# A change to a kernel

A Trainium2 kernel in Tile. Each change is traced through the code before it is run; then its result is given, and at the end why.

## The inputs

From the reference program:

~~~python
D_MODEL = 1024
BATCH = 1
SEQ = 1024
DEPTH = 2
GRID_W = 64
CTX_LEN = 256
EPS = 1e-6
POOL_WINDOWS = (2, 4, 8, 16)
POOL_GROUPS = len(POOL_WINDOWS)
POOL_GROUP_DIM = D_MODEL // 8
POOL_WIDTH = POOL_GROUPS * POOL_GROUP_DIM
SGU_HEADS = 4
SGU_HEAD_DIM = D_MODEL // 8
SGU_WIDTH = SGU_HEADS * SGU_HEAD_DIM
CHUNK = 128
AB_IN = 2 * POOL_WIDTH + 3 * SGU_WIDTH
AB_MIX = POOL_WIDTH + SGU_WIDTH
FNET_HEADS = 4
FNET_HEAD_DIM = D_MODEL // 8
FNET_WIDTH = FNET_HEADS * FNET_HEAD_DIM
MLA_HEADS = 8
QK_NOPE = 64
QK_ROPE = 32
V_DIM = 64
Q_LORA = D_MODEL // 4
KV_LORA = D_MODEL // 8
MLA_WIDTH = MLA_HEADS * V_DIM
CD_IN = 2 * FNET_WIDTH + Q_LORA + KV_LORA + QK_ROPE + MLA_WIDTH
CD_MIX = FNET_WIDTH + MLA_WIDTH
ROPE_AXIS = QK_ROPE // 2
ROPE_BASE = 10000.0
Q_BLOCK = 128
ALPHA = (2 * DEPTH) ** 0.25
BETA = (8 * DEPTH) ** -0.25
N_EVEN = (DEPTH + 1) // 2
N_ODD = DEPTH // 2
kernel_name = "hybrid_pool_sgu_fnet_mla_diffusion_block"
~~~

## The kernel

This version passes the check below. Parts that the changes do not touch are left out, as marked.

~~~python
import math
from contextlib import ExitStack
import numpy as np
import concourse.bass as bass
import concourse.tile as tile
from concourse import mybir
from concourse.masks import make_identity
F32 = mybir.dt.float32
F32R = mybir.dt.float32r
AF = mybir.ActivationFunctionType
ALU = mybir.AluOpType
AX = mybir.AxisListType
PSUM = bass.MemoryType.PSUM
DRAM = bass.MemoryType.DRAM
P = 128
D = 1024
S = 1024
C = 256
T = S + C
NT = T // P
NL = S // P
KT = D // P
EPS = 1e-6
ALPHA = 4 ** 0.25
WINDOWS = (2, 4, 8, 16)
HEADS = 8
ROPE = 32
NOPE = 64
VD = 64
DK = NOPE + ROPE
SCALE = DK ** -0.5
GRID_W = 64
R_C, R_CC, R_PS, R_G0, R_B0, R_BM0, R_BM1, R_QN, R_KN, R_ALL = 0, 8, 16, 20, 28, 36, 60, 84, 86, 87
def _f(ap):
    return ap.bitcast(F32)
def hybrid_block(tc, A):
    nc = tc.nc
    ctx = ExitStack()
    with ctx:
        _body(nc, tc, A, ctx)
def _body(nc, tc, A, ctx):
    def pool(name, bufs=1, side=None, space=None, stack=ctx):
        kw = {}
        if side:
            kw["side"] = side
        if space is not None:
            kw["space"] = space
        return stack.enter_context(tc.tile_pool(name=name, bufs=bufs, **kw))
    psums, st_ps = [], [ExitStack()]
    psums.append(pool("psum", space=PSUM, stack=st_ps[0]))
    def next_psum(name):
        st_ps[0].close()
        st_ps[0] = ctx.enter_context(ExitStack())
        psums.append(pool(name, space=PSUM, stack=st_ps[0]))
    con = pool("con")
    TR = (0, 5, 3, 5)
    def ps_mm(name, shape=(P, 512)):
        return psums[-1].tile(list(shape), F32, tag="mm", name=name, bufs=3)
    def ps_tr(name, shape=(P, 512)):
        return psums[-1].tile(list(shape), F32, tag="tr", name=name, bufs=TR[len(psums)])
    wp = pool("wp", bufs=2)
    keep = pool("keep")
    dram = pool("dram", space=DRAM)
    xn_d = dram.tile([S, D], F32, name="xn_d")
    ident = con.tile([P, P], F32, name="ident")
    make_identity(nc, ident)
    cols = con.tile([P, R_ALL], F32, name="cols")
    gate1_d = dram.tile([1, D], F32, name="gate1_d")
    def slot(pl, k, shape, dt, name):
        return pl.tile(shape, dt, tag=f"s{k}", name=name)
    def split(dH, dL, src, h="v", l="p"):
        if h == "v":
            nc.vector.tensor_copy(dH, src)
        else:
            nc.scalar.copy(dH, src)
        if l == "p":
            nc.gpsimd.tensor_sub(dL, src, _f(dH))
        else:
            nc.vector.tensor_sub(dL, src, _f(dH))
    class Weights:
        def __init__(self):
            self.order, self.state = [], {}
        def add(self, name, src, nk, n, dst=None, eng=None):
            self.order.append(name)
            self.state[name] = dict(src=src, nk=nk, n=n, dst=dst, eng=eng, todo=None)
        def fetch(self, name, lag=0.0, step=3.0, dst=None):
            w = self.state[name]
            if w["todo"] is not None:
                return
            nk, n = w["nk"], w["n"]
            if dst is None:
                h = wp.tile([P, 2048], F32R, tag="wH", name="wH_" + name)
                l = wp.tile([P, 2048], F32R, tag="wL", name="wL_" + name)
            else:
                h, l = dst
            h = h[:, :nk * n].rearrange("p (k n) -> p k n", k=nk)
            l = l[:, :nk * n].rearrange("p (k n) -> p k n", k=nk)
            w["hl"], w["todo"] = (h, l), []
            per = max(1, min(nk, 1024 // n))
            eng = w["eng"] or ("v", "p")
            for i, k0 in enumerate(range(0, nk, per)):
                kk = min(per, nk - k0)
                def step_fn(i=i, k0=k0, kk=kk):
                    split(h[:, k0:k0 + kk, :], l[:, k0:k0 + kk, :], w["raw"][i], eng[0], eng[1])
                def dma_fn(i=i, k0=k0, kk=kk):
                    raw = wp.tile([P, 1024], F32, tag="raw", name=f"raw_{name}_{k0}", bufs=3)
                    rv = raw[:, :kk * n].rearrange("p (k n) -> p k n", k=kk)
                    nc.sync.dma_start(out=rv, in_=w["src"][:, k0:k0 + kk, :])
                    w.setdefault("raw", {})[i] = rv
                w["todo"].append([dma_fn, step_fn, 0])
            for i, it in enumerate(w["todo"]):
                if i < 2:
                    self._go(it, 1)
                defer(lag + i * step, lambda it=it, i=i: (self._go(it, 2), i + 2 < len(w["todo"]) and
                                                         self._go(w["todo"][i + 2], 1)))
        @staticmethod
        def _go(it, upto):
            while it[2] < upto:
                it[it[2]]()
                it[2] += 1
        def use(self, name, ahead=True, lag=4.0, step=3.0):
            self.fetch(name)
            for it in self.state[name]["todo"]:
                self._go(it, 2)
            i = self.order.index(name)
            if ahead and i + 1 < len(self.order):
                self.fetch(self.order[i + 1], lag, step)
            return self.state[name]["hl"]
    W = Weights()
    def w_cols(w, c0, n):
        return w[:, c0:c0 + n].rearrange("(k p) n -> p k n", p=P)
    clock = [0.0]
    queue = []
    busy = [False]
    def defer(dt, fn):
        queue.append((clock[0] + dt, fn))
        queue.sort(key=lambda q: q[0])
    def tick(upto=None):
        if busy[0]:
            return
        busy[0] = True
        while queue and queue[0][0] <= (clock[0] if upto is None else upto):
            queue.pop(0)[1]()
        busy[0] = False
    def flush():
        tick(1e18)
    def spread(fns, dt, lag=0.0):
        for i, fn in enumerate(fns):
            defer(lag + i * dt, fn)
    def mm3(out, terms):
        width = 1
        for d_ in out.shape[1:]:
            width *= d_
        n = 3 * len(terms)
        i = 0
        for aH, aL, bH, bL in terms:
            for a, b in ((aH, bH), (aH, bL), (aL, bH)):
                nc.tensor.matmul(out, lhsT=a, rhs=b, start=(i == 0), stop=(i == n - 1))
                i += 1
            clock[0] += 3 * max(0.107, width * 0.000422)
            if i < n:
                tick()
    def rsqrt(sp, v, n, name, bias=EPS):
        s = sp.tile([P, n], F32, tag="rs_s", name="rs_s" + name, bufs=2)
        e = sp.tile([P, n], F32, tag="rs_e", name="rs_e" + name, bufs=2)
        r = sp.tile([P, n], F32, tag="rs_r", name="rs_r" + name, bufs=2)
        t = sp.tile([P, n], F32, tag="rs_t", name="rs_t" + name, bufs=2)
        nc.vector.tensor_scalar(e, v, 1.0, bias, op0=ALU.mult, op1=ALU.add)
        nc.scalar.activation(s, e, AF.Sqrt)
        nc.vector.reciprocal(r, s)
        nc.vector.tensor_mul(t, r, r)
        nc.vector.tensor_mul(t, t, e)
# ... lines 173 to 177 left out
    rows = ld.tile([R_ALL, P], F32, name="rows")
# ... lines 179 to 186 left out
    ones = hp.tile([P, P], F32, name="ones")
    nc.gpsimd.memset(ones, 1.0)
    tb = hp.tile([P, 8], F32, name="tb")
    scv = hp.tile([P, 2, KT], F32, name="scv")
    mod0 = hp.tile([P, 16, 2], F32, name="mod0")
    mod1 = hp.tile([P, 16, 2], F32, name="mod1")
# ... lines 193 to 207 left out
    mrow = ld.tile([2, 2048], F32, name="mrow")
# ... lines 209 to 216 left out
    def build_block(xs, sc_of, sh_of, hl, name):
        def step(kp):
            pt = ps_tr(f"pt{name}_{kp}", (P, 2, 256))
            for kk in range(2):
                for i in range(2):
                    k = 2 * kp + kk
                    nc.tensor.transpose(pt[:, kk, i * P:(i + 1) * P], xs[i][:, k * P:(k + 1) * P], ident)
            clock[0] += 0.44
            h32 = hp.tile([P, 2, 256], F32, tag="h32", name=f"h32{name}_{kp}", bufs=2)
            for kk in range(2):
                k = 2 * kp + kk
                nc.scalar.activation(h32[:, kk, :], pt[:, kk, :], AF.Identity, bias=sh_of(k), scale=sc_of(k))
            split(hl[:, 0, 2 * kp:2 * kp + 2, :], hl[:, 1, 2 * kp:2 * kp + 2, :], h32, "v", "p" if kp % 2 else "v")
# ... lines 230 to 241 left out
        hl = slot(keep if b in (0, 1) else var, b, [P, 2, KT, 256], F32R, f"h0_{b}")
        cnd = 0 if b < 4 else 1
        steps.append(build_block(xs, lambda k, cnd=cnd: mod0[:, 8 + k, cnd:cnd + 1],
                                 lambda k, cnd=cnd: mod0[:, k, cnd:cnd + 1], hl, f"a{b}"))
# ... lines 246 to 253 left out
    Y = [s_.rearrange("p (t k c) -> p t k c", t=4, k=KT) for s_ in S567]
    spare = S567[2][:, 2048:4096]
    gate0 = spare.rearrange("p (a d) -> p a d", a=2)
    def y_of(seg, k):
        return Y[seg][:, 0:(4 if seg < 2 else 2), k, :]
    SEG = ((0, 512), (512, 512), (1024, 256))
    def t_group(wh, wl, hs, evac, segs=(0, 1, 2)):
        for sg in segs:
            n = SEG[sg][1]
            for j in range(2):
                ps = ps_mm("ps_mm")
                for bb in range(n // 256):
                    h = hs[2 * sg + bb]
                    mm3(ps[:, bb * 256:(bb + 1) * 256],
                        [(wh[:, k, j * P:(j + 1) * P], wl[:, k, j * P:(j + 1) * P], h[:, 0, k, :], h[:, 1, k, :])
                         for k in range(KT)])
                evac(sg, j, ps[:, :n])
                tick()
# ... lines 272 to 276 left out
    def aux(src, nk, n, h, l, name):
        raw = wp.tile([P, 1024], F32, tag="raw", name="raw_" + name, bufs=3)
        rv = raw[:, :nk * n].rearrange("p (k n) -> p k n", k=nk)
        nc.sync.dma_start(out=rv, in_=src)
        split(h, l, raw[:, :nk * n], "v", "p")
    def weighted(w, c0, cnds, acc, name, done):
        def step(k):
            raw = wp.tile([P, 1024], F32, tag="raw", name=f"rawm{name}{k}", bufs=3)
            nc.sync.dma_start(out=raw, in_=w[k * P:(k + 1) * P, c0:c0 + 1024])
            def add():
                for i, cn in enumerate(cnds):
                    s = scv[:, cn, k:k + 1]
                    for q in range(2):
# ... lines 290 to 295 left out
                        else:
                            tmp = hp.tile([P, 512], F32, tag="h32", name="tmp", bufs=2)
# ... lines 298 to 303 left out
    def gate_rows(b, cnds, dst, name):
        def done(acc):
            out = dst
            if out is None:
                out = wp.tile([P, 1024], F32, tag="raw", name="gate1", bufs=3).rearrange("p (a d) -> p a d", a=1)
            br = wp.tile([P, D], F32, tag="raw", name="br" + name, bufs=3)
# ... lines 310 to 320 left out
    def mod_cols(q):
        def done(acc):
            ps = ps_tr("ps_t1", (P, 8, 2))
            def one(i, j):
                nc.tensor.matmul(ps[:, j, i:i + 1], lhsT=acc(i, slice(j * P, (j + 1) * P)), rhs=ones[:, 0:1],
                                 start=True, stop=True)
                clock[0] += 0.21
            spread([lambda i=i, j=j: one(i, j) for i in range(2) for j in range(8)] + [lambda: mod_add(q, ps)], 1.4)
        return done
    def mod_add(q, ps):
        m = mod1[:, q * 8:(q + 1) * 8, :]
        for c2 in range(2):
            nc.vector.tensor_add(m[:, :, c2], ps[:, :, c2], cols[:, R_BM1 + 8 * q:R_BM1 + 8 * q + 8])
        if q == 1:
            fold()
    def fold():
        nc.vector.tensor_scalar(mod1[:, 8:16, :], mod1[:, 8:16, :], 1.0, 1.0, op0=ALU.mult, op1=ALU.add)
        for c2 in range(2):
            nc.vector.tensor_mul(tb, mod1[:, 8:16, c2], cols[:, R_B0:R_B0 + 8])
            nc.vector.tensor_add(mod1[:, 0:8, c2], mod1[:, 0:8, c2], tb)
            nc.vector.tensor_mul(mod1[:, 8:16, c2], mod1[:, 8:16, c2], cols[:, R_G0:R_G0 + 8])
    def acc_in(slab):
        def acc(i, c):
            h, o = c.start // 512, c.start % 512
            a0 = (2 * i + h) * D + 512 + o
            return slab[:, a0:a0 + c.stop - c.start]
        return acc
# ... lines 348 to 353 left out
    pwH = pp.tile([P, 4 * P], F32R, name="pwH")
    pwL = pp.tile([P, 4 * P], F32R, name="pwL")
    ec = pp.tile([P, 4, 32], F32, name="ec")
    nc.gpsimd.dma_start(out=ec, in_=A["edge"].partition_broadcast(P))
    PADW = 8 + S + 8 + C + 8
    OFF = (8, 8 + 512, 8 + S + 8)
    half_done = set()
    def pool_sums(g, a):
        cur, m = a, 0
        for lv in range(g + 1):
            nx = pp.tile([P, PADW], F32, tag="S", name=f"S{g}{lv}", bufs=2)
# ... lines 365 to 370 left out
        for q, e0 in enumerate((8, S, 8 + S + 8, 8 + S + C)):
            nc.gpsimd.tensor_mul(cur[:, e0:e0 + 8], cur[:, e0:e0 + 8], ec[:, g, q * 8:(q + 1) * 8])
        return cur
    def pool_diff(g, a, cur, sg):
        n, o = SEG[sg][1], OFF[sg]
        d32 = spare[:, PADW:PADW + 512]
        dH = pp.tile([P, 512], F32R, tag="dH", name="dH")
        dL = pp.tile([P, 512], F32R, tag="dL", name="dL")
        nc.vector.scalar_tensor_tensor(d32[:, :n], cur[:, o:o + n], 1.0 / WINDOWS[g], a[:, o:o + n],
                                       op0=ALU.mult, op1=ALU.subtract)
        split(dH[:, :n], dL[:, :n], d32[:, :n], "s", "v")
        defer(4.0, lambda: pool_mix(g, sg, dH, dL))
    def pool_mix(g, sg, dH, dL):
        n = SEG[sg][1]
        ps = ps_tr("ps_p")
        mm3(ps[:, :n], [(pwH[:, g * P:(g + 1) * P], pwL[:, g * P:(g + 1) * P], dH[:, :n], dL[:, :n])])
        y, pv, sc = y_of(sg, g), ps[:, :n].rearrange("p (t c) -> p t c", c=P), cols[:, R_PS + g:R_PS + g + 1]
        if (sg, g) in half_done:
            nc.vector.scalar_tensor_tensor(y, pv, sc, y, op0=ALU.mult, op1=ALU.mult)
        else:
            nc.scalar.activation(y, pv, AF.Copy, scale=sc)
        half_done.add((sg, g))
    def pool_group(g, a, lag, step):
        cur = pool_sums(g, a)
        spread([lambda sg=sg: pool_diff(g, a, cur, sg) for sg in range(3)], step, lag)
    for ch in (1, 0):
# ... lines 397 to 399 left out
        pads = [pp.tile([P, PADW], F32, tag="pad", name=f"pad{ch}"), spare[:, 0:PADW]]
        for pd in pads:
            for a0 in (0, 8 + S, PADW - 8):
                nc.gpsimd.memset(pd[:, a0:a0 + 8], 0.0)
        def ev_a(sg, j, ps, pads=pads):
            nc.scalar.copy(pads[j][:, OFF[sg]:OFF[sg] + SEG[sg][1]], ps)
        t_group(wh, wl, h0, ev_a)
# ... lines 407 to 409 left out
        def ev_ga(sg, j, ps, ch=ch):
            g = 2 * ch + j
            y, pv, n = y_of(sg, g), ps.rearrange("p (t c) -> p t c", c=P), SEG[sg][1]
            if (sg, g) in half_done:
                sl = hp.tile([P, 512], F32, tag="h32", name="slg", bufs=2)[:, :n]
                nc.scalar.activation(sl, ps, AF.Silu)
                nc.vector.tensor_mul(y, sl.rearrange("p (t c) -> p t c", c=P), y)
            else:
                nc.scalar.activation(y, pv, AF.Silu)
            half_done.add((sg, g))
# ... lines 420 to 424 left out
    wsH = sv.tile([P, 4 * P], F32R, name="wsH")
    wsL = sv.tile([P, 4 * P], F32R, name="wsL")
    bsb = sv.tile([P, 4, P], F32, name="bsb")
    aux(A["ab_sgu_wT"], 4, P, wsH, wsL, "ws")
    nc.gpsimd.dma_start(out=bsb, in_=A["ab_sgu_b"].partition_broadcast(P))
    def v_norm(ch, t, vr):
        mv = sv.tile([P, 4, 2], F32, tag="mv", name="mv", bufs=2)
        for j in range(4):
            bs = sv.tile([P, 6], F32, tag="bs", name="bs", bufs=4)
# ... lines 434 to 436 left out
        vH = sv.tile([P, 512], F32R, tag="vH", name="vH", bufs=3)
        vL = sv.tile([P, 512], F32R, tag="vL", name="vL", bufs=3)
# ... lines 439 to 444 left out
    def v_gate(ch, t, vH, vL):
        pf = ps_tr("pf", (P, 2, P))
        for j in range(2):
            hd = 2 * ch + j
            mm3(pf[:, j, :], [(vH[:, j * P:(j + 1) * P], vL[:, j * P:(j + 1) * P],
                               wsH[:, hd * P:(hd + 1) * P], wsL[:, hd * P:(hd + 1) * P])])
        nc.vector.tensor_add(Y[t // 4][:, t % 4, 4 + 2 * ch:6 + 2 * ch, :], pf, bsb[:, 2 * ch:2 * ch + 2, :])
    for ch in range(2):
        wh, wl = W.use(f"v{ch}")
        for t in range(NT):
# ... lines 455 to 458 left out
            if t % 2 == 0:
                vr = hp.tile([P, 512], F32, tag="h32", name="vr", bufs=2)
# ... lines 461 to 464 left out
    for ch in range(2):
        wh, wl = W.use(f"u{ch}")
        def ev_u(sg, j, ps, ch=ch):
            y = y_of(sg, 4 + 2 * ch + j)
            nc.vector.tensor_mul(y, ps.rearrange("p (t c) -> p t c", c=P), y)
        t_group(wh, wl, h0, ev_u)
    for ch in range(2):
        wh, wl = W.use(f"gb{ch}")
        def ev_g(sg, j, ps, ch=ch):
            y = y_of(sg, 4 + 2 * ch + j)
            sl = hp.tile([P, 512], F32, tag="h32", name="sl", bufs=2)
            n = SEG[sg][1]
            nc.scalar.activation(sl[:, :n], ps, AF.Silu)
            nc.vector.tensor_mul(y, sl[:, :n].rearrange("p (t c) -> p t c", c=P), y)
# ... lines 479 to 503 left out
    def y_split(t):
        yhl = lp.tile([P, 2, KT, P], F32R, tag="yhl", name=f"yhl{t}", bufs=2)
        split(yhl[:, 0], yhl[:, 1], Y[t // 4][:, t % 4], "v", "p" if t else "v")
        return yhl
    def y_mm(ps, yhl, n):
        wh, wl = wo[n]
        mm3(ps[:, (n % 2) * 256:(n % 2 + 1) * 256],
            [(yhl[:, 0, k, :], yhl[:, 1, k, :], wh[:, k, :], wl[:, k, :]) for k in range(KT)])
    def residual(r, bs, ps, q, gate, res):
        c = slice(q * 512, (q + 1) * 512)
        nc.vector.tensor_mul(r[:, c], ps, gate[:, c])
        nc.vector.scalar_tensor_tensor(r[:, c], res[:, c], ALPHA, r[:, c], op0=ALU.mult, op1=ALU.add)
        nc.vector.bn_stats(bs[:, q, :], r[:, c])
    def row_norm(sp, r, bs, name):
        mv = sp.tile([P, 2], F32, tag="mv", name="mv" + name, bufs=2)
        nc.vector.bn_aggr(mv, bs.rearrange("p a b -> p (a b)"))
        rs = rsqrt(sp, mv[:, 1:2], 1, name)
        nb = sp.tile([P, 1], F32, tag="nb", name="nb" + name, bufs=2)
        nc.vector.tensor_scalar(nb, mv[:, 0:1], rs, -1.0, op0=ALU.mult, op1=ALU.mult)
        return rs, nb
# ... lines 524 to 526 left out
        nc.scalar.activation(r, r, AF.Identity, bias=nb, scale=rs)
# ... lines 528 to 540 left out
    for t in range(NT):
# ... lines 542 to 556 left out
        xt = wp.tile([P, D], F32, tag="raw", name=f"xr{t}", bufs=3)
        nc.sync.dma_start(out=xt, in_=src)
        r = S567[t // 4][:, (t % 4) * D:(t % 4 + 1) * D]
        bs = lp.tile([P, 2, 6], F32, tag="bs", name=f"bs{t}", bufs=2)
# ... lines 561 to 577 left out
    cH = slot(keep, 0, [P, 2 * S + T], F32R, "cH")
    keep2 = pool("keep2", stack=st_k)
    cL = keep2.tile([P, 2 * S + T], F32R, name="cL")
    krn = keep2.tile([P, NT, ROPE], F32, name="krn")
    st_lq, st4 = ExitStack(), ExitStack()
    lq = pool("lq", stack=st_lq)
    def c_post(t, ps, ss):
        lat = t < NL
        rs = rsqrt(lq, ss, 2, "q")
        z = lq.tile([P, 384], F32, tag="z", name="z", bufs=2)
        if lat:
            nc.vector.tensor_scalar(z[:, 0:256], ps[:, 0:256], rs[:, 0:1], None, op0=ALU.mult)
        nc.vector.tensor_scalar(z[:, 256:384], ps[:, 256:384], rs[:, 1:2], None, op0=ALU.mult)
        nc.vector.tensor_copy(krn[:, t, :], ps[:, 384:416])
        defer(2.0, lambda: c_turn(t, z))
    def c_turn(t, z):
        lat = t < NL
        js = range(0 if lat else 2, 3)
        pt = ps_tr("pt_c", (P, 3, P))
# ... lines 597 to 599 left out
        zt = lq.tile([P, 3, P], F32, tag="zt", name="zt", bufs=2)
# ... lines 601 to 608 left out
    for t in range(NT):
# ... lines 610 to 613 left out
        ps = ps_mm("ps_c")
        mm3(ps[:, c0:416], [(h[:, 0, k, o:o + P], h[:, 1, k, o:o + P], halves[k // 4][0][:, k % 4, c0:416],
                             halves[k // 4][1][:, k % 4, c0:416]) for k in range(KT)])
        ss = lq.tile([P, 2], F32, tag="ss", name="ss", bufs=2)
        sq = lq.tile([P, 256], F32, tag="sq", name="sq", bufs=1)
# ... lines 619 to 625 left out
    def rope_k():
        ktab = lq.tile([P, 2, NL, ROPE], F32, name="ktab")
        nc.gpsimd.dma_start(out=ktab, in_=A["ropeN"])
        t1 = lq.tile([P, NL, ROPE], F32, name="t1")
        t2 = lq.tile([P, NL, ROPE], F32, name="t2")
        nc.vector.tensor_mul(t1, krn[:, 0:NL, :], ktab[:, 0])
        for ax in range(2):
            for hf in range(2):
                d0, s0 = ax * 16 + hf * 8, ax * 16 + (1 - hf) * 8
                nc.vector.tensor_mul(t2[:, :, d0:d0 + 8], krn[:, 0:NL, s0:s0 + 8], ktab[:, 1, :, d0:d0 + 8])
        nc.vector.tensor_add(krn[:, 0:NL, :], t1, t2)
    defer(6.0, rope_k)
    acc1 = lq.tile([P, D], F32, name="acc1")
    spread(weighted(wm1, 2048, (0,), lambda i, c: acc1[:, c], "g1", gate_rows(A["cd_b_mod"], (0,), None, "g1")), 3.8, 1.0)
    X = slot(var, 7, [P, NL, 512], F32, "X")
# ... lines 641 to 656 left out
    def fold_x(hd, dst):
        c = slice(hd * P, (hd + 1) * P)
        xm = fp.tile([P, 1024], F32, tag="xm", name="xm")
        xpp = fp.tile([P, 4, P], F32, tag="xpp", name="xpp")
        m3 = xm.rearrange("p (t c) -> p t c", c=P)
        nc.gpsimd.tensor_sub(m3[:, 0:4], X[:, 0:4, c], X[:, 4:8, c])
        nc.gpsimd.tensor_add(xpp, X[:, 0:4, c], X[:, 4:8, c])
        nc.gpsimd.tensor_add(m3[:, 4:6], xpp[:, 0:2], xpp[:, 2:4])
        nc.gpsimd.tensor_sub(m3[:, 6:8], xpp[:, 0:2], xpp[:, 2:4])
        split(dst[:, 0], dst[:, 1], xm, "s", "p")
        xh_of[hd] = dst
    defer(8.0, lambda: fold_x(0, fp.tile([P, 2, 1024], F32R, name="xh0")))
    for dst, nm in ((fg, "fg"), (dg, "dg")):
        for ch in range(2):
            wh, wl = W.use(f"{nm}{ch}")
            def ev_s(sg, j, ps, dst=dst, ch=ch):
                nc.scalar.activation(dst[:, 2 * ch + j, sg * 512:(sg + 1) * 512], ps, AF.Silu)
            t_group(wh, wl, h1, ev_s, (0, 1))
    flush()
    k1H, k1L = W.use("k1", lag=0.0, step=0.0)
    k2H, k2L = W.use("k2", ahead=False)
    YT = [slot(var, 2 + pr, [P, 2, 2, S], F32R, f"YT{pr}") for pr in range(2)]
    xs4 = slot(var, 4, [P, 2, 2, 1024], F32R, "xs4")
    uv = slot(var, 5, [P, 2, 2, 1024], F32R, "uv")
    def stage1(hd):
        xh = xh_of[hd]
        def xt_(hl, i):
            return xh[:, hl, i * P:(i + 1) * P]
        po = ps_mm("po")
        mm3(po, [(xt_(0, i), xt_(1, i), k1H[:, i, :], k1L[:, i, :]) for i in range(4)])
        pe = ps_mm("pe")
        mm3(pe[:, 0:256], [(xt_(0, 4 + i), xt_(1, 4 + i), k2H[:, i, :], k2L[:, i, :]) for i in range(2)])
        mm3(pe[:, 256:512], [(xt_(0, 6 + i), xt_(1, 6 + i), k2H[:, 2 + i, :], k2L[:, 2 + i, :]) for i in range(2)])
        uvh = uv[:, hd % 2]
        po3 = po.rearrange("p (v n) -> p v n", v=2)
# ... lines 692 to 695 left out
        u5 = fp.tile([P, 2], F32, tag="u5", name="u5", bufs=2)
        for e in range(2):
            nc.vector.tensor_copy(u5[:, e:e + 1], pe[:, 128:129])
        nc.scalar.copy(odd[0], po3)
        nc.vector.tensor_sub(odd[1], po3, _f(odd[0]))
        nc.scalar.copy(even[0], pe4)
        for v in range(2):
            nc.vector.tensor_sub(even[1][:, v], pe4[:, v], _f(even[0][:, v]))
        for i in range(2):
            nc.vector.tensor_scalar(uvh[:, i, 768:769], u5[:, 0:1], 0.0, 0.0, op0=ALU.mult, op1=ALU.mult)
        u5r = fp.tile([P, 2, 2], F32R, tag="u5r", name="u5r", bufs=2)
        split(u5r[:, 0, :], u5r[:, 1, :], u5, "v", "v")
        return uvh, u5r
    def stage2(hd, uvh, u5r):
        cs = lambda hl, v: (k2H, k2L)[hl][:, 4, v * P:(v + 1) * P]
        pP = ps_tr("pP")
        pQ = ps_tr("pQ")
        p5 = ps_tr("p5", (P, 2))
        mm3(pQ, [(cs(0, 1), cs(1, 1), uvh[:, 0, 512:1024], uvh[:, 1, 512:1024])])
        mm3(pP, [(cs(0, 0), cs(1, 0), uvh[:, 0, 0:512], uvh[:, 1, 0:512])])
        mm3(p5, [(cs(0, 0), cs(1, 0), u5r[:, 0, :], u5r[:, 1, :])])
        qs = fp.tile([P, 512], F32, tag="xpp", name="qs")
        nc.scalar.copy(qs, pQ)
        y = fp.tile([P, S], F32, tag="xm", name="y")
        nc.vector.tensor_sub(y[:, 1:512:2], pP[:, 0:256], qs[:, 0:256])
        nc.vector.tensor_add(y[:, 1023:512:-2], pP[:, 0:256], qs[:, 0:256])
        nc.vector.tensor_sub(y[:, 0:512:4], pP[:, 256:384], qs[:, 256:384])
        nc.vector.tensor_add(y[:, 1020:512:-4], pP[:, 257:384], qs[:, 257:384])
        nc.vector.tensor_sub(y[:, 2:512:4], pP[:, 384:512], qs[:, 384:512])
        nc.vector.tensor_add(y[:, 1022:512:-4], pP[:, 384:512], qs[:, 384:512])
        nc.vector.tensor_copy(y[:, 512:513], p5[:, 0:1])
        yt = YT[hd // 2]
        split(yt[:, hd % 2, 0], yt[:, hd % 2, 1], y, "s", "p")
    fold_x(1, xs4[:, 1])
    mid = {}
    for hd in range(5):
# ... lines 732 to 738 left out
    for ot in range(4):
        for q in range(2):
            ps = ps_mm("ps_y")
            s = slice(q * 512, (q + 1) * 512)
            mm3(ps, [(fwH[:, i, ot * P:(ot + 1) * P], fwL[:, i, ot * P:(ot + 1) * P],
                      YT[i // 2][:, i % 2, 0, s], YT[i // 2][:, i % 2, 1, s]) for i in range(4)])
            nc.vector.tensor_mul(fg[:, ot, s], ps, fg[:, ot, s])
# ... lines 746 to 750 left out
    st5 = ExitStack()
    ap_ = pool("ap", side="right", stack=st5)
    wqH, wqL = W.use("wq", lag=0.0, step=0.0)
    wkH, wkL = W.use("wk", ahead=False)
    kT = [ap_.tile([DK, 2, T], F32R, name=f"kT{i}") for i in range(2)]
    tab = ap_.tile([P, S], F32, name="tab")
    nc.gpsimd.dma_start(out=tab[NOPE:DK], in_=A["ropeT"][:, 0, :])
    nc.gpsimd.dma_start(out=tab[DK:P], in_=A["ropeT"][:, 1, :])
    krp = [ap_.tile([P, 256], F32, tag=f"{nm}", name="krp", bufs=1) for nm in ("o", "qsw")]
    ckH = cH[:, 2 * S:2 * S + T]
    ckL = cL[:, 2 * S:2 * S + T]
    for i in range(2):
        nc.vector.memset(krp[i][:, 0:DK], 0.0)
    for t in range(NT):
        nc.vector.tensor_copy(krp[t % 2][:, NOPE:DK], krn[:, t, :])
        pt = ps_tr("pt_k")
        nc.tensor.transpose(pt[:DK, :P], krp[t % 2][:, 0:DK], ident)
        s = slice(t * P, (t + 1) * P)
        for i in range(2):
            nc.scalar.copy(kT[i][NOPE:DK, 0, s], pt[NOPE:DK, :P])
        nc.vector.tensor_sub(kT[0][NOPE:DK, 1, s], pt[NOPE:DK, :P], _f(kT[0][NOPE:DK, 0, s]))
        nc.vector.tensor_sub(kT[1][NOPE:DK, 1, s], pt[NOPE:DK, :P], _f(kT[1][NOPE:DK, 0, s]))
    qT_of, V_of, P_of, mx_of = {}, {}, {}, {}
    def k_piece(hd, sg):
        a0, n = SEG[sg]
        pk = ps_tr("pk")
        cw = slice(hd * NOPE, (hd + 1) * NOPE)
        mm3(pk[0:NOPE, :n], [(wkH[:, 0, cw], wkL[:, 0, cw], ckH[:, a0:a0 + n], ckL[:, a0:a0 + n])])
        kt = kT[hd % 2]
        nc.scalar.copy(kt[0:NOPE, 0, a0:a0 + n], pk[0:NOPE, :n])
        nc.vector.tensor_sub(kt[0:NOPE, 1, a0:a0 + n], pk[0:NOPE, :n], _f(kt[0:NOPE, 0, a0:a0 + n]))
    def q_piece(hd, qq):
        if hd not in qT_of:
            qT_of[hd] = ap_.tile([DK, 2, S], F32R, tag="qT", name=f"qT{hd}", bufs=2)
        qT = qT_of[hd]
        s = slice(qq * 256, (qq + 1) * 256)
        pq = ps_tr("pq")[:, 0:256]
        cw = slice(hd * P, (hd + 1) * P)
        mm3(pq, [(wqH[:, k, cw], wqL[:, k, cw], cH[:, k * S + qq * 256:k * S + qq * 256 + 256],
                  cL[:, k * S + qq * 256:k * S + qq * 256 + 256]) for k in range(2)])
        q32 = ap_.tile([P, 256], F32, tag="q32", name="q32", bufs=1)
        qs = ap_.tile([P, 256], F32, tag="qsw", name="qsw", bufs=1)
        nc.scalar.activation(q32, pq, AF.Copy, scale=SCALE)
        nc.vector.tensor_mul(qs[NOPE:DK], q32[DK:P], tab[DK:P, s])
        nc.gpsimd.tensor_mul(q32[NOPE:DK], q32[NOPE:DK], tab[NOPE:DK, s])
        nc.gpsimd.tensor_add(q32[NOPE:DK], q32[NOPE:DK], qs[NOPE:DK])
        split(qT[:, 0, s], qT[:, 1, s], q32[0:DK], "s", "p")
    def v_piece(pr, t):
        if pr not in V_of:
            V_of[pr] = ap_.tile([P, NT, 2, 2, VD], F32R, tag="V", name=f"V{pr}", bufs=2)
        V = V_of[pr]
        pv = ps_tr("pv")[:, 0:P]
        ts_ = slice(t * P, (t + 1) * P)
        cw = slice(512 + pr * P, 512 + (pr + 1) * P)
        mm3(pv, [(ckH[:, ts_], ckL[:, ts_], wkH[:, 0, cw], wkL[:, 0, cw])])
        pv3 = pv.rearrange("p (h d) -> p h d", d=VD)
        nc.scalar.copy(V[:, t, :, 0, :], pv3)
        nc.vector.tensor_sub(V[:, t, :, 1, :], pv3, _f(V[:, t, :, 0, :]))
    def s_piece(i, j):
        hd, qt = i // NL, i % NL
        qT, kt = qT_of[hd], kT[hd % 2]
        k0, n = SEG[j]
        qs_ = slice(qt * P, (qt + 1) * P)
        if j == 0:
            mx_of[i] = ap_.tile([P, 10], F32, tag="mx", name="mx", bufs=4), []
        mx, sc = mx_of[i]
        if j < 2:
            sc.append(psums[-1].tile([P, 512 + 512 * j], F32, tag=f"s{j}", name=f"s{j}", bufs=2 - j))
        ps = sc[0][:, :] if j == 0 else sc[1][:, (j - 1) * 512:(j - 1) * 512 + n]
        mm3(ps, [(qT[:, 0, qs_], qT[:, 1, qs_], kt[:, 0, k0:k0 + n], kt[:, 1, k0:k0 + n])])
        if j == 0:
            nc.vector.tensor_reduce(out=mx[:, 0:1], in_=ps, axis=AX.X, op=ALU.max)
        if j < 2:
            return
        nc.vector.tensor_reduce(out=mx[:, 1:2], in_=sc[1][:, 0:768], axis=AX.X, op=ALU.max)
        nc.vector.tensor_reduce(out=mx[:, 3:4], in_=mx[:, 0:2], axis=AX.X, op=ALU.max, negate=True)
        p32 = ap_.tile([P, T], F32, tag="p32", name=f"p32_{i}", bufs=5)
        for e, (e0, en) in ((1, (512, 768)), (0, (0, 512))):
            nc.scalar.activation(p32[:, e0:e0 + en], sc[e][:, :en], AF.Exp, bias=mx[:, 3:4], scale=1.0,
                                 accum_out=mx[:, 4 + e:5 + e])
        nc.vector.tensor_reduce(out=mx[:, 7:8], in_=mx[:, 4:6], axis=AX.X, op=ALU.add)
        nc.vector.reciprocal(mx[:, 8:9], mx[:, 7:8])
        nc.gpsimd.tensor_scalar(p32, p32, mx[:, 8:9], 1.0, op0=ALU.mult, op1=ALU.mult)
        P_of[i] = p32
    pT_of, av_of = {}, {}
    def t_piece(B, kp):
        pt = ps_tr("pt_p")
        for kk in range(2):
            for i in range(2):
                k = 2 * kp + kk
                nc.tensor.transpose(pt[:, kk * 256 + i * P:kk * 256 + (i + 1) * P],
                                    P_of[2 * B + i][:, k * P:(k + 1) * P], ident)
        pT = ap_.tile([P, 2, 512], F32R, tag="pT", name="pT", bufs=3)
        nc.scalar.copy(pT[:, 0, :], pt)
        nc.vector.tensor_sub(pT[:, 1, :], pt, _f(pT[:, 0, :]))
        pT_of[B, kp] = pT
    def a_piece(B, kp):
        hd, qb = B // 4, B % 4
        if kp == 0:
            av_of[B] = psums[-1].tile([P, 256], F32, tag="av", name="av", bufs=1)
        av = av_of[B]
        pT = pT_of.pop((B, kp))
        for kk in range(2):
            k = 2 * kp + kk
            vv = V_of[hd // 2][:, k, hd % 2].rearrange("p a d -> p (a d)")
            for hl in (1, 0):
                nc.tensor.matmul(av, lhsT=vv, rhs=pT[:, hl, kk * 256:(kk + 1) * 256],
                                 start=(k == 0 and hl == 1), stop=(k == NT - 1 and hl == 0))
        if kp < NT // 2 - 1:
            return
        o = ap_.tile([P, 256], F32, tag="o", name="o", bufs=1)
        lo, hi = (slice(0, 64), slice(64, 128)) if hd % 2 == 0 else (slice(64, 128), slice(0, 64))
        nc.scalar.copy(o[lo], av[hi])
        nc.vector.tensor_add(o[lo], av[lo], o[lo])
        dv = dg[lo, hd // 2, qb * 256:(qb + 1) * 256]
        nc.gpsimd.tensor_mul(dv, dv, o[lo])
    NB = HEADS * 4
    LEAD = 4
    LAG = 2
    ORDER = "TSXATSXATSSXATSXATSXA"
    for sg in range(3):
        k_piece(0, sg)
    for qq in range(4):
        q_piece(0, qq)
    for i in range(LEAD):
        for j in range(3):
            s_piece(i, j)
        for t in range(i * 3, min(NT, i * 3 + 3)):
            v_piece(0, t)
    behind = []
    for B in range(NB):
        hd, qb = B // 4, B % 4
        extra = {}
        if hd + 1 < HEADS:
            n_ = hd + 1
            if qb == 0:
                extra = {0: (k_piece, n_, 0), 1: (k_piece, n_, 1), 2: (k_piece, n_, 2), 3: (q_piece, n_, 0),
                         4: (q_piece, n_, 1)}
            elif qb == 1:
                extra = {0: (q_piece, n_, 2), 2: (q_piece, n_, 3)}
            elif hd < HEADS - 2:
                v0 = 5 * (hd % 2) + 2 * (qb - 2)
                extra = {1: (v_piece, hd // 2 + 1, v0), 3: (v_piece, hd // 2 + 1, v0 + 1)}
                if qb == 3:
                    extra[4] = (v_piece, hd // 2 + 1, v0 + 2)
        nxt = [(i, j) for i in (2 * B + LEAD, 2 * B + LEAD + 1) if i < HEADS * NL for j in range(3)]
        kp, xp_ = 0, 0
        for tok in ORDER:
            if tok == "T":
                t_piece(B, kp)
                behind.append((B, kp))
                kp += 1
            elif tok == "S" and nxt:
                s_piece(*nxt.pop(0))
            elif tok == "X":
                if xp_ in extra:
                    fn, a1, a2 = extra[xp_]
                    fn(a1, a2)
                xp_ += 1
            elif tok == "A" and len(behind) > LAG:
                a_piece(*behind.pop(0))
        if hd == HEADS - 1 and qb == 0:
            W.fetch("z0", 2.0, 0.0)
            W.fetch("z1", 2.0, 0.0)
        clock[0] += 8.0
        tick()
    for bk in behind:
        a_piece(*bk)
    flush()
    st5.close()
    st_k.close()
    next_psum("psum_b")
    st6 = ExitStack()
    fin = pool("fin", stack=st6)
    wo = [W.use("z0", ahead=False), W.use("z1", ahead=False)]
    for n in (2, 3):
        hl = fin.tile([P, 2, 2048], F32R, name=f"wz{n}")
        W.state[f"z{n}"]["eng"] = (("v", "p"), ("s", "v"))[n - 2]
        W.fetch(f"z{n}", 0.0, 0.0, dst=(hl[:, 0, :], hl[:, 1, :]))
        wo.append(W.use(f"z{n}", ahead=False))
    gate1 = fin.tile([P, D], F32, name="gate1")
    nc.gpsimd.dma_start(out=gate1, in_=gate1_d.partition_broadcast(P))
    vec = {}
    for nm in ("ab_ln_g", "ab_ln_b", "cd_ln_g", "cd_ln_b"):
        vec[nm] = fin.tile([P, D], F32, name="v_" + nm)
        nc.gpsimd.dma_start(out=vec[nm], in_=A[nm].partition_broadcast(P))
    def z_ready(t):
        s = slice(t * P, (t + 1) * P)
        yhl = fin.tile([P, 2, KT, P], F32R, tag="yhl", name=f"yz{t}", bufs=2)
        for i, src in enumerate((fg, dg)):
            k = slice(4 * i, 4 * i + 4)
            split(yhl[:, 0, k], yhl[:, 1, k], src[:, :, s], "v", "p" if i else "v")
        xt = fin.tile([P, D], F32, tag="xt", name=f"xf{t}", bufs=2)
        nc.sync.dma_start(out=xt, in_=xn_d[s, :])
        nc.gpsimd.tensor_mul(xt, xt, vec["ab_ln_g"])
        nc.gpsimd.tensor_add(xt, xt, vec["ab_ln_b"])
        return yhl, xt
    ready = [z_ready(0), z_ready(1)]
    for t in range(NL):
        yhl, xt = ready[t]
        r = fin.tile([P, D], F32, tag="r", name=f"rz{t}", bufs=2)
        bs = fin.tile([P, 2, 6], F32, tag="bs", name=f"bz{t}", bufs=2)
        for q in range(2):
# ... lines 954 to 956 left out
            residual(r, bs, ps, q, gate1, xt)
        if t + 2 < NL:
            ready.append(z_ready(t + 2))
        rs, nb = row_norm(fin, r, bs, f"z{t}")
        for q in range(2):
            c = slice(q * 512, (q + 1) * 512)
            nc.scalar.activation(r[:, c], r[:, c], AF.Identity, bias=nb, scale=rs)
            nc.vector.tensor_mul(r[:, c], r[:, c], vec["cd_ln_g"][:, c])
            nc.vector.tensor_add(r[:, c], r[:, c], vec["cd_ln_b"][:, c])
# ... lines 966 to 968 left out
def _tables():
    edge = np.ones((4, 32), np.float32)
    for g, w in enumerate(WINDOWS):
        for si, L in enumerate((S, C)):
            t = np.arange(L)
            cnt = np.clip(t + w - w // 2, 0, L) - np.clip(t - w // 2, 0, L)
# ... lines 975 to 982 left out
    m = np.arange(128)[None, :]
    a0 = 2 * np.pi * ((n * 4 * m) % 1024) / 1024
    s0 = np.sin(a0)
    s0[:, 0] = np.cos(np.pi * np.arange(256))
    a2 = 2 * np.pi * ((n * (4 * m + 2)) % 1024) / 1024
    i = np.arange(128)
    ac = 2 * np.pi * ((i[:, None] * i[None, :]) % 128) / 128
    nrm = 1.0 / math.sqrt(1024 * 128)
    dft2 = np.concatenate([
        np.concatenate([np.cos(a0), s0], 1),
        np.concatenate([np.cos(a2), np.sin(a2)], 1),
        np.concatenate([np.cos(ac) * nrm, np.sin(ac) * nrm], 1)], 0)
    rowp = (np.arange(S) // GRID_W).astype(np.float32)
    colp = (np.arange(S) % GRID_W).astype(np.float32)
    inv = (np.float32(10000.0) ** (-np.arange(0, 16, 2, dtype=np.float32) / np.float32(16))).astype(np.float32)
    cos = np.zeros((S, ROPE), np.float32)
    sin = np.zeros((S, ROPE), np.float32)
    for ax, pos in enumerate((rowp, colp)):
        ang = (pos[:, None] * inv).astype(np.float32)
        for hf in range(2):
            o = ax * 16 + hf * 8
            cos[:, o:o + 8] = np.cos(ang)
            sin[:, o:o + 8] = np.sin(ang) * (-1.0 if hf == 0 else 1.0)
    ropeT = np.stack([cos.T, sin.T], 1)
    ropeN = np.stack([cos.reshape(NL, P, ROPE), sin.reshape(NL, P, ROPE)], 0).transpose(2, 0, 1, 3)
    return {"edge": edge, "dft1": dft1.astype(np.float32), "dft2": dft2.astype(np.float32),
            "ropeT": ropeT, "ropeN": np.ascontiguousarray(ropeN)}
def _layout(inputs):
# ... lines 1011 to 1021 left out
    a["ab_sgu_b"] = g["ab_sgu_b"][0]
    wq = g["cd_w_q_up"][0].reshape(256, HEADS, DK)
    rope = wq[:, :, NOPE:]
    swap = rope.reshape(256, HEADS, 2, 2, 8)[:, :, :, ::-1, :].reshape(256, HEADS, ROPE)
    a["cd_w_q"] = np.concatenate([wq, swap], 2).reshape(256, HEADS * P)
    wkv = g["cd_w_kv_up"][0].reshape(P, HEADS, NOPE + VD)
    a["cd_w_kv"] = np.concatenate([wkv[:, :, :NOPE].reshape(P, -1), wkv[:, :, NOPE:].reshape(P, -1)], 1)
    a.update(_tables())
    return {k: np.ascontiguousarray(v) for k, v in a.items()}
def kernel(**inputs):
    import concourse.bacc as bacc
    from concourse.bass_utils import run_bass_kernel_spmd
    arrays = _layout(inputs)
    nc = bacc.Bacc("TRN2", target_bir_lowering=False, num_devices=1)
    A = {k: nc.dram_tensor(f"in_{k}", v.shape, F32, kind="ExternalInput").ap() for k, v in arrays.items()}
    A["out"] = nc.dram_tensor("out_x", (S, D), F32, kind="ExternalOutput").ap()
    with tile.TileContext(nc) as tc:
        hybrid_block(tc, A)
    r = run_bass_kernel_spmd(nc, [{f"in_{k}": v for k, v in arrays.items()}], core_ids=[0])
    return r.results[0]["out_x"].reshape(1, S, D)
~~~

## The check

Each version is built for the chip and then run in the instruction-level simulator with its race detector on. The run must end, and the outputs must be finite and agree with the reference within bounds. A version can fail by a data race, a semaphore race, a deadlock, NaN or inf, wrong values, a read of memory that it has not written, or a refusal by the build. The simulator fills memory that was never written with NaN and refuses most reads of bytes that still belong to an earlier tile. Tile gives a tile its slot at its first write; tiles of one tag take their slots in the order in which the code first writes them, while other ready work may be reordered; a deadlock over slots is found when the kernel is built.

## Change 1, to the kernel above

~~~diff
--- before.py
+++ after.py
@@ -54,6 +54,7 @@
         psums.append(pool(name, space=PSUM, stack=st_ps[0]))
     con = pool("con")
     TR = (0, 5, 3, 5)
+    PATTERN = ("SEMHSRxSLMMyTAHTEozLdXAxHTEyLXz", "SEMHSRxSLMMyATHAEzLTHAELX")
     def ps_mm(name, shape=(P, 512)):
         return psums[-1].tile(list(shape), F32, tag="mm", name=name, bufs=3)
     def ps_tr(name, shape=(P, 512)):
@@ -770,15 +771,30 @@
             nc.scalar.copy(kT[i][NOPE:DK, 0, s], pt[NOPE:DK, :P])
         nc.vector.tensor_sub(kT[0][NOPE:DK, 1, s], pt[NOPE:DK, :P], _f(kT[0][NOPE:DK, 0, s]))
         nc.vector.tensor_sub(kT[1][NOPE:DK, 1, s], pt[NOPE:DK, :P], _f(kT[1][NOPE:DK, 0, s]))
-    qT_of, V_of, P_of, mx_of = {}, {}, {}, {}
+    qT_of, V_of, P_of, mx_of, pT_of = {}, {}, {}, {}, {}
+    todo = {c: [] for c in "SMERGTHLAodXxyz"}
+    def put(c, *fns):
+        todo[c[0]].append((c, fns))
+    def run(tokens):
+        for t in tokens:
+            if todo[t]:
+                c, fns = todo[t].pop(0)
+                fns[0]()
+                if len(fns) > 1:
+                    put(c[1:], *fns[1:])
+    def pin(ins):
+        return tc.keep_in_program_order(ins)
+    def mm3p(out, aH, aL, bH, bL):
+        for i, (a, b) in enumerate(((aH, bH), (aH, bL), (aL, bH))):
+            pin(nc.tensor.matmul(out, lhsT=a, rhs=b, start=(i == 0), stop=(i == 2)))
     def k_piece(hd, sg):
         a0, n = SEG[sg]
         pk = ps_tr("pk")
         cw = slice(hd * NOPE, (hd + 1) * NOPE)
-        mm3(pk[0:NOPE, :n], [(wkH[:, 0, cw], wkL[:, 0, cw], ckH[:, a0:a0 + n], ckL[:, a0:a0 + n])])
+        mm3p(pk[0:NOPE, :n], wkH[:, 0, cw], wkL[:, 0, cw], ckH[:, a0:a0 + n], ckL[:, a0:a0 + n])
         kt = kT[hd % 2]
-        nc.scalar.copy(kt[0:NOPE, 0, a0:a0 + n], pk[0:NOPE, :n])
-        nc.vector.tensor_sub(kt[0:NOPE, 1, a0:a0 + n], pk[0:NOPE, :n], _f(kt[0:NOPE, 0, a0:a0 + n]))
+        put("xy", lambda: pin(nc.scalar.copy(kt[0:NOPE, 0, a0:a0 + n], pk[0:NOPE, :n])),
+            lambda: pin(nc.vector.tensor_sub(kt[0:NOPE, 1, a0:a0 + n], pk[0:NOPE, :n], _f(kt[0:NOPE, 0, a0:a0 + n]))))
     def q_piece(hd, qq):
         if hd not in qT_of:
             qT_of[hd] = ap_.tile([DK, 2, S], F32R, tag="qT", name=f"qT{hd}", bufs=2)
@@ -786,15 +802,27 @@
         s = slice(qq * 256, (qq + 1) * 256)
         pq = ps_tr("pq")[:, 0:256]
         cw = slice(hd * P, (hd + 1) * P)
-        mm3(pq, [(wqH[:, k, cw], wqL[:, k, cw], cH[:, k * S + qq * 256:k * S + qq * 256 + 256],
-                  cL[:, k * S + qq * 256:k * S + qq * 256 + 256]) for k in range(2)])
-        q32 = ap_.tile([P, 256], F32, tag="q32", name="q32", bufs=1)
-        qs = ap_.tile([P, 256], F32, tag="qsw", name="qsw", bufs=1)
-        nc.scalar.activation(q32, pq, AF.Copy, scale=SCALE)
-        nc.vector.tensor_mul(qs[NOPE:DK], q32[DK:P], tab[DK:P, s])
-        nc.gpsimd.tensor_mul(q32[NOPE:DK], q32[NOPE:DK], tab[NOPE:DK, s])
-        nc.gpsimd.tensor_add(q32[NOPE:DK], q32[NOPE:DK], qs[NOPE:DK])
-        split(qT[:, 0, s], qT[:, 1, s], q32[0:DK], "s", "p")
+        n = 0
+        for k in range(2):
+            x = slice(k * S + qq * 256, k * S + qq * 256 + 256)
+            for a, b in ((wqH, cH), (wqH, cL), (wqL, cH)):
+                pin(nc.tensor.matmul(pq, lhsT=a[:, k, cw], rhs=b[:, x], start=(n == 0), stop=(n == 5)))
+                n += 1
+        t32 = []
+        def take():
+            t32.append(ap_.tile([P, 256], F32, tag="q32", name="q32", bufs=1))
+            pin(nc.scalar.activation(t32[0], pq, AF.Copy, scale=SCALE))
+        def turn():
+            q32 = t32[0]
+            qs = ap_.tile([P, 256], F32, tag="qsw", name="qsw", bufs=1)
+            pin(nc.vector.tensor_mul(qs[NOPE:DK], q32[DK:P], tab[DK:P, s]))
+            pin(nc.gpsimd.tensor_mul(q32[NOPE:DK], q32[NOPE:DK], tab[NOPE:DK, s]))
+            pin(nc.gpsimd.tensor_add(q32[NOPE:DK], q32[NOPE:DK], qs[NOPE:DK]))
+        def parts():
+            q32 = t32[0]
+            pin(nc.scalar.copy(qT[:, 0, s], q32[0:DK]))
+            pin(nc.gpsimd.tensor_sub(qT[:, 1, s], q32[0:DK], _f(qT[:, 0, s])))
+        put("xyz", take, turn, parts)
     def v_piece(pr, t):
         if pr not in V_of:
             V_of[pr] = ap_.tile([P, NT, 2, 2, VD], F32R, tag="V", name=f"V{pr}", bufs=2)
@@ -802,10 +830,10 @@
         pv = ps_tr("pv")[:, 0:P]
         ts_ = slice(t * P, (t + 1) * P)
         cw = slice(512 + pr * P, 512 + (pr + 1) * P)
-        mm3(pv, [(ckH[:, ts_], ckL[:, ts_], wkH[:, 0, cw], wkL[:, 0, cw])])
+        mm3p(pv, ckH[:, ts_], ckL[:, ts_], wkH[:, 0, cw], wkL[:, 0, cw])
         pv3 = pv.rearrange("p (h d) -> p h d", d=VD)
-        nc.scalar.copy(V[:, t, :, 0, :], pv3)
-        nc.vector.tensor_sub(V[:, t, :, 1, :], pv3, _f(V[:, t, :, 0, :]))
+        put("xy", lambda: pin(nc.scalar.copy(V[:, t, :, 0, :], pv3)),
+            lambda: pin(nc.vector.tensor_sub(V[:, t, :, 1, :], pv3, _f(V[:, t, :, 0, :]))))
     def s_piece(i, j):
         hd, qt = i // NL, i % NL
         qT, kt = qT_of[hd], kT[hd % 2]
@@ -814,36 +842,42 @@
         if j == 0:
             mx_of[i] = ap_.tile([P, 10], F32, tag="mx", name="mx", bufs=4), []
         mx, sc = mx_of[i]
+        ps = psums[-1].tile([P, n], F32, tag="mm", name=f"s{j}", bufs=4)
+        sc.append(ps)
+        mm3p(ps, qT[:, 0, qs_], qT[:, 1, qs_], kt[:, 0, k0:k0 + n], kt[:, 1, k0:k0 + n])
+        def top():
+            pin(nc.vector.tensor_reduce(out=mx[:, j:j + 1], in_=ps, axis=AX.X, op=ALU.max))
+            if j == 2:
+                pin(nc.vector.tensor_reduce(out=mx[:, 3:4], in_=mx[:, 0:3], axis=AX.X, op=ALU.max, negate=True))
         if j < 2:
-            sc.append(psums[-1].tile([P, 512 + 512 * j], F32, tag=f"s{j}", name=f"s{j}", bufs=2 - j))
-        ps = sc[0][:, :] if j == 0 else sc[1][:, (j - 1) * 512:(j - 1) * 512 + n]
-        mm3(ps, [(qT[:, 0, qs_], qT[:, 1, qs_], kt[:, 0, k0:k0 + n], kt[:, 1, k0:k0 + n])])
-        if j == 0:
-            nc.vector.tensor_reduce(out=mx[:, 0:1], in_=ps, axis=AX.X, op=ALU.max)
-        if j < 2:
+            put("M", top)
             return
-        nc.vector.tensor_reduce(out=mx[:, 1:2], in_=sc[1][:, 0:768], axis=AX.X, op=ALU.max)
-        nc.vector.tensor_reduce(out=mx[:, 3:4], in_=mx[:, 0:2], axis=AX.X, op=ALU.max, negate=True)
         p32 = ap_.tile([P, T], F32, tag="p32", name=f"p32_{i}", bufs=5)
-        for e, (e0, en) in ((1, (512, 768)), (0, (0, 512))):
-            nc.scalar.activation(p32[:, e0:e0 + en], sc[e][:, :en], AF.Exp, bias=mx[:, 3:4], scale=1.0,
-                                 accum_out=mx[:, 4 + e:5 + e])
-        nc.vector.tensor_reduce(out=mx[:, 7:8], in_=mx[:, 4:6], axis=AX.X, op=ALU.add)
-        nc.vector.reciprocal(mx[:, 8:9], mx[:, 7:8])
-        nc.gpsimd.tensor_scalar(p32, p32, mx[:, 8:9], 1.0, op0=ALU.mult, op1=ALU.mult)
         P_of[i] = p32
-    pT_of, av_of = {}, {}
+        def raise_(e):
+            e0, en = SEG[e]
+            pin(nc.scalar.activation(p32[:, e0:e0 + en], sc[e], AF.Exp, bias=mx[:, 3:4], scale=1.0,
+                                     accum_out=mx[:, 4 + e:5 + e]))
+        def inv():
+            pin(nc.vector.tensor_reduce(out=mx[:, 7:8], in_=mx[:, 4:7], axis=AX.X, op=ALU.add))
+            pin(nc.vector.reciprocal(mx[:, 8:9], mx[:, 7:8]))
+            pin(nc.gpsimd.tensor_scalar(p32, p32, mx[:, 8:9], 1.0, op0=ALU.mult, op1=ALU.mult))
+        put("MEEER", top, lambda: raise_(0), lambda: raise_(1), lambda: raise_(2), inv)
     def t_piece(B, kp):
         pt = ps_tr("pt_p")
         for kk in range(2):
             for i in range(2):
                 k = 2 * kp + kk
-                nc.tensor.transpose(pt[:, kk * 256 + i * P:kk * 256 + (i + 1) * P],
-                                    P_of[2 * B + i][:, k * P:(k + 1) * P], ident)
-        pT = ap_.tile([P, 2, 512], F32R, tag="pT", name="pT", bufs=3)
-        nc.scalar.copy(pT[:, 0, :], pt)
-        nc.vector.tensor_sub(pT[:, 1, :], pt, _f(pT[:, 0, :]))
-        pT_of[B, kp] = pT
+                pin(nc.tensor.transpose(pt[:, kk * 256 + i * P:kk * 256 + (i + 1) * P],
+                                        P_of[2 * B + i][:, k * P:(k + 1) * P], ident))
+        def high():
+            pT_of[B, kp] = ap_.tile([P, 2, 512], F32R, tag="pT", name="pT", bufs=3)
+            pin(nc.scalar.copy(pT_of[B, kp][:, 0, :], pt))
+        def low():
+            pT = pT_of[B, kp]
+            pin(nc.vector.tensor_sub(pT[:, 1, :], pt, _f(pT[:, 0, :])))
+        put("HLA", high, low, lambda: a_piece(B, kp))
+    av_of = {}
     def a_piece(B, kp):
         hd, qb = B // 4, B % 4
         if kp == 0:
@@ -853,69 +887,70 @@
         for kk in range(2):
             k = 2 * kp + kk
             vv = V_of[hd // 2][:, k, hd % 2].rearrange("p a d -> p (a d)")
-            for hl in (1, 0):
-                nc.tensor.matmul(av, lhsT=vv, rhs=pT[:, hl, kk * 256:(kk + 1) * 256],
-                                 start=(k == 0 and hl == 1), stop=(k == NT - 1 and hl == 0))
+            for hl in (0, 1):
+                pin(nc.tensor.matmul(av, lhsT=vv, rhs=pT[:, hl, kk * 256:(kk + 1) * 256],
+                                     start=(k == 0 and hl == 0), stop=(k == NT - 1 and hl == 1)))
         if kp < NT // 2 - 1:
             return
         o = ap_.tile([P, 256], F32, tag="o", name="o", bufs=1)
         lo, hi = (slice(0, 64), slice(64, 128)) if hd % 2 == 0 else (slice(64, 128), slice(0, 64))
-        nc.scalar.copy(o[lo], av[hi])
-        nc.vector.tensor_add(o[lo], av[lo], o[lo])
         dv = dg[lo, hd // 2, qb * 256:(qb + 1) * 256]
-        nc.gpsimd.tensor_mul(dv, dv, o[lo])
+        def join():
+            pin(nc.vector.tensor_add(o[lo], av[lo], o[lo]))
+            pin(nc.gpsimd.tensor_mul(dv, dv, o[lo]))
+        put("od", lambda: pin(nc.scalar.copy(o[lo], av[hi])), join)
     NB = HEADS * 4
     LEAD = 4
-    LAG = 2
-    ORDER = "TSXATSXATSSXATSXATSXA"
-    for sg in range(3):
-        k_piece(0, sg)
-    for qq in range(4):
-        q_piece(0, qq)
+    side = []
+    for n_ in range(1, HEADS):
+        for sg in range(3):
+            side.append((4 * n_ - 2, 4 * n_ - 6, k_piece, n_, sg))
+        for qq in range(4):
+            side.append((4 * n_ - 2 + qq, 4 * n_ - 6 + qq, q_piece, n_, qq))
+    for pr in range(1, HEADS // 2):
+        for t in range(NT):
+            side.append((8 * pr, 8 * pr - 8, v_piece, pr, t))
+    side.sort(key=lambda x: x[0])
+    def aside(B):
+        for x in side:
+            if x[1] <= B:
+                side.remove(x)
+                put("X", lambda: x[2](x[3], x[4]))
+                return
+    early = [(k_piece, 0, sg) for sg in range(3)] + [(q_piece, 0, qq) for qq in range(4)]
+    for fn, a1, a2 in early:
+        fn(a1, a2)
+        run("xyz")
+    vs = [(v_piece, 0, t) for t in range(NT)]
     for i in range(LEAD):
         for j in range(3):
-            s_piece(i, j)
-        for t in range(i * 3, min(NT, i * 3 + 3)):
-            v_piece(0, t)
-    behind = []
+            put("S", lambda i=i, j=j: s_piece(i, j))
+        run("SMSMSMEEER")
+        for _ in range(3):
+            if vs:
+                fn, a1, a2 = vs.pop(0)
+                fn(a1, a2)
+                run("xy")
+        run("z")
     for B in range(NB):
-        hd, qb = B // 4, B % 4
-        extra = {}
-        if hd + 1 < HEADS:
-            n_ = hd + 1
-            if qb == 0:
-                extra = {0: (k_piece, n_, 0), 1: (k_piece, n_, 1), 2: (k_piece, n_, 2), 3: (q_piece, n_, 0),
-                         4: (q_piece, n_, 1)}
-            elif qb == 1:
-                extra = {0: (q_piece, n_, 2), 2: (q_piece, n_, 3)}
-            elif hd < HEADS - 2:
-                v0 = 5 * (hd % 2) + 2 * (qb - 2)
-                extra = {1: (v_piece, hd // 2 + 1, v0), 3: (v_piece, hd // 2 + 1, v0 + 1)}
-                if qb == 3:
-                    extra[4] = (v_piece, hd // 2 + 1, v0 + 2)
-        nxt = [(i, j) for i in (2 * B + LEAD, 2 * B + LEAD + 1) if i < HEADS * NL for j in range(3)]
-        kp, xp_ = 0, 0
-        for tok in ORDER:
-            if tok == "T":
-                t_piece(B, kp)
-                behind.append((B, kp))
-                kp += 1
-            elif tok == "S" and nxt:
-                s_piece(*nxt.pop(0))
-            elif tok == "X":
-                if xp_ in extra:
-                    fn, a1, a2 = extra[xp_]
-                    fn(a1, a2)
-                xp_ += 1
-            elif tok == "A" and len(behind) > LAG:
-                a_piece(*behind.pop(0))
-        if hd == HEADS - 1 and qb == 0:
+        for half in range(2):
+            i = 2 * B + LEAD + half
+            if i < HEADS * NL:
+                for j in range(3):
+                    put("S", lambda i=i, j=j: s_piece(i, j))
+            if half == 0:
+                for kp in range(NT // 2):
+                    put("T", lambda B=B, kp=kp: t_piece(B, kp))
+            for _ in range(PATTERN[half].count("X")):
+                aside(B)
+            run(PATTERN[half])
+        if B == NB - 4:
             W.fetch("z0", 2.0, 0.0)
             W.fetch("z1", 2.0, 0.0)
         clock[0] += 8.0
         tick()
-    for bk in behind:
-        a_piece(*bk)
+    while any(todo.values()):
+        run("EMRTHLAodXxyz")
     flush()
     st5.close()
     st_k.close()
~~~

### Trace

1. Hunks in order.
 - `PATTERN`: two token strings.
 - `todo`, `put`, `run`, `pin`, `mm3p`: deferred stages, and a per-instruction order request.
 - `k_piece`, `q_piece`, `v_piece`: evacuation moves to tokens x, y, z; tags "tr", "q32", "qsw", "V" and tiles `kT`, `qT`.
 - `s_piece`: tags "s0", "s1" go; three "mm" tiles with `bufs=4`; mx columns 0:3 and 4:7.
 - `t_piece`, `a_piece`: tokens T, H, L, A, o, d; hi/lo order in `av` swapped.
 - Loop: `side` list with deadlines and releases, `aside`, two halves per B, a closing drain.

2. PSUM banks. TR has entries 5, 3, 5, and "psum_b" is the third pool if `TR[3]` applies there; the line opening the second is not printed. With TR = 3 there: tr 3, mm 4, av 1 make 8 banks of 2 KiB. The old set was tr 3, s0 2, s1 1 tile of 4 KiB (2 banks), av 1: also 8. Fits.

3. Token counts. Half 0: S 3, M 3, E 3, R 1, T 3, H 3, L 3, A 2, X 2, x 2, y 2, z 2, o 1, d 1. Half 1: S 3, M 3, E 3, R 1, T 2, H 3, L 3, A 3, X 1, x 1, y 1, z 1. Positions below count from 1; h0 and h1 name the halves.

4. Chain mechanics. `put("MEEER", top, ...)` leaves "EEER" with four functions after M, and so on; lengths match. "HLA", "xyz", "od" match too. All keys are in `todo`. In `aside`, `x` is captured, but the function returns at once, so the binding stays. S lambdas bind i and j by default arguments.

5. Score tiles. In a half: S1 j0, M3, S5 j1, S8 j2, M10, M11, E17 raise 0, E27 (h0) or E23 (h1) raise 1, E2 of the next half raise 2, R6. New j0 takes the fourth mm slot; new j1 takes the old j0 slot, freed by raise 0 a half earlier; new j2 takes old j1. Every release precedes its taker on the engines involved. `mx[:, 0:3]` is written by three tops before the negated reduce to column 3; columns 4, 5, 6 by three Exp before `mx[:, 4:7]` is summed. Covered.

6. Transposes and AV, run by hand for B=0. h0: T13 kp0, H15, T16 kp1, L20, A23 kp0, H25 kp1, T26 kp2, L29 kp1. h1: H4 kp2, L9, A13 kp1, T14 kp3, H15, A16 kp2, L19, T20 kp4, H21, A22 kp3, L24. kp4 remains in A and runs at A14 of the next h0, then o18, d21, and only at A23 does the next `av` start. With one av slot this is the right order. At most two or three pT are alive, with `bufs=3`. The steady state repeats; after B=31 the drain runs A, o, d.

7. Can "p32", `bufs=5`, deadlock? In B, tiles 2B..2B+3 are live; 2B+4 starts at E17 of h0 and makes five. Tile 2B+5 starts at E17 of h1, while kp4 of B is transposed at T20, later in the code. So the Scalar Exp waits for a PE transpose written after it. What does T20 need? PE predecessors: A16 needs kp2, from H4 and L9, both before E17; T14 needs a tr slot; S8 needs an mm slot freed by E27 of h0. T20's tr slot: kp2's was freed by L9. R6 needs E2. None of these needs E17 or a later Scalar instruction. With order kept per engine, T20 proceeds, both p32 slots free, and Exp goes on.
 If `keep_in_program_order` meant an order across all engines, E17 would have to precede T20 and the cycle would close. Its definition is not printed; the per-engine reading fits streams that are independent, which the Trainium skill states of the engines. This remains the main open risk.

8. The tr slots around side work: sequence kp0, kp1, X22, kp2, X30, kp3, kp4, X25, with three slots. X22's piece is evacuated at x24, y28; X30's at x7, y12 of h1; X25's at x7, y12 of the next h0. kp1 is freed at L29 before X30, X22 at y28 before T14, kp2 at L9. Each next tile finds a slot whose release precedes it on both engines. q32, one slot: z31, z18 and z19 end each use before the next x24 or x7 that takes it. Closed.

9. Are side pieces in time? Three X per B. B0: k of head 1; B1: q0, q1, q2; B2: q3, two k of head 2; B3: k, q0, q1; B4: q2, two v of pair 1; B5, B6: three v each; B7: two v, q3. B8: k of head 3 three times; B9: q0, q1, q2; B10: q3, two k; then the period of 8 repeats, to q3 of head 7 at B26. Head n is first read at B=4n-2: head 1 at B2, whose q0 was finished at z31 of B1; head 2 at B6, whose q0 came in B3; head 3 at B10, whose q0 came at X22 of B9 and ended at z31. A third-slot piece finishes only at z19 of the next B, so does any have a deadline there? q2 of head 1 at B1 has deadline 4, k at B8 has 10, q3 of head 2 at B7 has 9, finished in B8. None is late.

10. Do they come too early? `kT[hd % 2]`: head n-2 ends its S at B=4n-7, release is 4n-6. `qT`, two slots: the same. V of pair 2 is first taken at B12, while pair 0 ends with A14 of B8. No old accessor follows a new first write.

11. First stretch: each `early` piece runs "xyz" at once; `SMSMSMEEER` finishes rows 0 to 3; v pieces go 3, 3, 3, 1 with "xy", so all ten precede the loop.

12. `a_piece` flags: start at k=0, hl=0 and stop at k=9, hl=1, the first and last issued; the first clears the bank's bits as the Trainium skill's PSUM page requires. Joins read one PSUM operand each. The new operands use the old slices; `qs` and its inputs start at partition 96 for both inputs.

13. Fetch of z0, z1 after B=28 needs the wq and wk slots if those two hold wH/wL; the last q, k and v pieces ended by B27. `mm3p` drops clock steps; `flush()` and `use` still complete the loads.

14. Weighing: no wrong value, unwritten read or bank surplus was found. The riskiest new access is the Exp into p32 for row 2B+5 ahead of T20; it closes because the PE reaches T20 from H4, L9 and H15 alone. The remaining doubt is the unprinted order call. Forecast: it passes.

Verdict before the run: it passes the check (chance of passing: 77 in 100).

### Result

The version passed the check.

## Why change 1 passed

A near version deadlocked:

~~~text
DeadlockException: Deadlock detected!
Tile wH_z0_12197 (needed by I-12209, InstTensorCopy from kernel.py::74) is waiting for a slot of tag 'wH' of pool 'wp' (bufs=2); all of that tag's slots are held by wH_wk_7875, wH_wq_7865.
Tile raw_z1_4_12207 (needed by I-12208, InstDMACopy from kernel.py::109) is waiting for a slot of tag 'raw' of pool 'wp' (bufs=3); all of that tag's slots are held by raw_z0_0_12199, raw_z0_4_12201, raw_z1_0_12205.
Tile av_8364 (needed by I-8365, InstMatmult from kernel.py::891) is waiting for a slot of tag 'av' (without tag= or offset=, a tile's tag is its name) of pool 'psum_a' (bufs=1); all of that tag's slots are held by av_8232.
[cut]
~~~

From that version to this one:

~~~diff
--- before.py
+++ after.py
@@ -55,5 +55,5 @@
     con = pool("con")
     TR = (0, 5, 3, 5)
-    PATTERN = ("SEMHSRxSLdMMyTAHTEzLXAxHTEyLXoz", "SEMHSRxSLdMMyATHAEzLTHAELXo")
+    PATTERN = ("SEMHSRxSLMMyTAHTEozLdXAxHTEyLXz", "SEMHSRxSLMMyATHAEzLTHAELX")
     def ps_mm(name, shape=(P, 512)):
         return psums[-1].tile(list(shape), F32, tag="mm", name=name, bufs=3)
~~~

Most likely to break: the single `av` slot, `bufs=1`. In `PATTERN[0]` the last `a_piece` of a block runs at the first A (14th token); `o` (18th) and `d` (21st) read `av`; the second A (23rd) starts the next `av`. Both readers precede the first write that needs the slot, and nothing between them waits for a later PE instruction.

The near version has A at 15 and 22, `o` at 30, `d` only at 10 of the next half. The new `av` matmul then waits for `join`. If each engine keeps its order (the definition of `pin`'s call is not printed), the PE holds the next S behind that matmul. The M at 3 of that half, on Vector, needs that S and precedes the `d` at 10. The cycle closes.

The message names `av_8364` waiting for `av_8232` in `psum_a`; the rest of the chain is likely, since the message is cut. The `wH` and `raw` waits for z0 and z1 look like consequences: `wH` is still held by wq and wk, some of whose readers come later than the stuck block. The rule, a slot freed only after its last reader, comes from Tile's behaviour and the message.

The build found the deadlock, so no chip run was involved.

The trace in hindsight. Step 6 decided it: "A14 ... then o18, d21, and only at A23 does the next `av` start", with one slot; recounted, these positions hold. It did not test the cross-engine loop that a late `d` makes.

Step 12 is false in "`qs` and its inputs start at partition 96": the written `qs[NOPE:DK]` starts at 64; only `q32[DK:P]` and `tab[DK:P]` start at 96. Step 14 names the p32 Exp as "riskiest new access"; the near version broke at `av`. Its "H4, L9 and H15 alone" is also false: H15 copies kp3, which neither A16 nor T20 needs, and step 7 itself names the `mm` slot freed by E27.

Step 7's per-engine reading of `keep_in_program_order` was a guess. The pass excludes the all-engine order that its cycle would need. Step 2's bank sum is settled too, and the near message confirms step 13's holders of `wH`.

To carry over. When a kernel fixes per-engine order by a token string, check for each single-slot tile that its last readers' tokens come before the next first write, and that no reader sits behind an instruction needing work queued after that write on the producer's engine.
